# Hybrid RWKV and forgetting-attention transformer block with a gated feed-forward

A Trainium2 kernel in Tile, and a series of changes to it. Each change is traced through the code, then its result is given.

Weights are streamed in by `wload` and split into a high and a low float32r part, and `mm3` forms each product from three matmuls into PSUM. `run` walks the list of projection jobs, loading the next weights before it issues the matmuls of the job before. The longer work, such as the chunked RWKV recurrence in `rwkv_bg`, `forget_gate` and `fox_bg`, is written as generators that `slot` resumes between matmuls, according to a clock kept while the kernel is built. These streams share rings of SBUF tiles by tag (`e`, `z`, `m` and others) and a PSUM ring of tag `aux`; Tile derives all semaphores and hands a slot on once the former tile's accesses are over. The two branches are then gated, merged, added to the input, normalised and passed through the feed-forward part.

## The inputs

The reference program's inputs, by name, type and shape:

~~~text
x: float32 [1, 256, 2048]
meta_tokens: float32 [16, 2048]
norm1_g: float32 [1, 2048]
w_in: float32 [1, 2048, 10704]
rwkv_mu: float32 [1, 3520]
rwkv_w0: float32 [1, 1024]
rwkv_w2: float32 [1, 96, 1024]
rwkv_a0: float32 [1, 1024]
rwkv_a2: float32 [1, 96, 1024]
rwkv_g2: float32 [1, 256, 1024]
rwkv_k_k: float32 [1, 1024]
rwkv_k_a: float32 [1, 1024]
rwkv_r_k: float32 [1, 16, 64]
rwkv_gn_w: float32 [1, 1024]
rwkv_gn_b: float32 [1, 1024]
fox_q_norm_g: float32 [1, 64]
fox_k_norm_g: float32 [1, 64]
fox_f_bias: float32 [1, 16]
w_branch_a: float32 [1, 1024, 2048]
w_branch_b: float32 [1, 1024, 2048]
w_o: float32 [1, 2048, 2048]
norm2_g: float32 [1, 2048]
w_gate_up: float32 [1, 2048, 11264]
w_down: float32 [1, 5632, 2048]
~~~

## The kernel

This version passes the check below. Parts that the changes do not touch are left out, as marked.

~~~python
import math
from contextlib import ExitStack
import concourse.bass as bass
import concourse.tile as tile
from concourse import mybir
from concourse._compat import with_exitstack
from concourse.masks import make_identity
F32 = mybir.dt.float32
F32R = mybir.dt.float32r
I32 = mybir.dt.int32
AF = mybir.ActivationFunctionType
ALU = mybir.AluOpType
AX = mybir.AxisListType
PSUM = bass.MemoryType.PSUM
DRAM = bass.MemoryType.DRAM
P = 128
D = 2048
NMETA = 16
T = 256
L = NMETA + T
HD = 64
W = 1024
DFF = 5632
RMS_EPS = 1e-6
GN_EPS = 64e-5
KAPPA = math.exp(-0.5)
NEG = -1.0e30
KT = D // P
C_FOX = 3520
C_FL = 6592
C_GATE = 6608
RAWB = 3
WB = 3
HOP = 1200
PREP = 3000
LANE = 7000
GAP = 300
LERP = 4000
ZB = 6
STEP = 600
PSM = 3
NORM = 8000
MANUAL = True
EB = 8
AHEAD = 3
GATEB = 3
@with_exitstack
def hybrid_block(ctx, tc, A, out, dbg=None):
    nc = tc.nc
    dbg = dbg or {}
    LANEQ = nc.sync
# ... lines 52 to 54 left out
    def dump(name, ap):
        if name in dbg:
            nc.sync.dma_start(dbg[name], ap)
    cp = ctx.enter_context(tc.tile_pool(name="cp", bufs=1))
    wp = ctx.enter_context(tc.tile_pool(name="wp", bufs=1))
    psm = ctx.enter_context(tc.tile_pool(name="psm", bufs=PSM, space=PSUM))
    psa = ctx.enter_context(tc.tile_pool(name="psa", bufs=8 - PSM, space=PSUM))
    dp = ctx.enter_context(tc.tile_pool(name="dp", bufs=1, space=DRAM))
    def main_ps(name):
        return psm.tile([P, 512], F32, tag="main", name=name)
    def aux_ps(name):
        return psa.tile([P, 512], F32, tag="aux", name=name)
    ident = cp.tile([P, P], F32, tag="ident", name="ident")
    make_identity(nc, ident)
    bones = cp.tile([P, P], F32, tag="bones", name="bones")
    nc.gpsimd.memset(bones, 0.0)
    bsum = cp.tile([P, 2], F32, tag="bsum", name="bsum")
    nc.gpsimd.memset(bsum, 0.0)
    mup = cp.tile([P, P], F32, tag="mup", name="mup")
    moff = {}
    lvls = (16, 32)
    for b in lvls:
        moff[b] = cp.tile([P, HD], F32, tag=f"moff{b}", name=f"moff{b}")
        nc.gpsimd.memset(moff[b], 0.0)
    mask16 = cp.tile([P, 4], F32, tag="mask16", name="mask16")
    nc.gpsimd.memset(mask16, 1.0)
    cmask = cp.tile([P, P], F32, tag="cmask", name="cmask")
# ... lines 82 to 106 left out
    scanm = cp.tile([P, L], F32, tag="scanm", name="scanm")
# ... lines 108 to 110 left out
    ones = cp.tile([P, 1], F32, tag="ones", name="ones")
    nc.gpsimd.memset(ones, 1.0)
    xp_pool = tc.tile_pool(name="xp", bufs=1, reuse_waits="tile")
    xp = xp_pool.__enter__()
    xh = xp.tile([P, KT, L], F32R, tag="xh", name="xh")
    xl = xp.tile([P, KT, L], F32R, tag="xl", name="xl")
    rsb = xp.tile([P, L], F32, tag="rsb", name="rsb")
    lo_pool = tc.tile_pool(name="lo", bufs=1, reuse_waits="tile")
    lo = lo_pool.__enter__()
    y_pool = tc.tile_pool(name="yp", bufs=1, side="right", reuse_waits="tile")
    yp = y_pool.__enter__()
    ya = yp.tile([P, 8, T], F32, tag="ya", name="ya")
    yb = yp.tile([P, 8, T], F32, tag="yb", name="yb")
    fx_pool = tc.tile_pool(name="fx", bufs=1, side="right", reuse_waits="tile")
    fx = fx_pool.__enter__()
    rw_pool = tc.tile_pool(name="rw", bufs=1, side="right", reuse_waits="tile")
    rw = rw_pool.__enter__()
    def et(name):
        return rw.tile([P, 2, L], F32, tag="e", name=name, bufs=EB)
    def ot(name):
        return rw.tile([P, 2, T], F32, tag="o", name=name, bufs=3)
    def mt(name):
        return rw.tile([P, 8, HD], F32, tag="m", name=name, bufs=6)
    def st_(name):
        return rw.tile([P, 2, HD], F32, tag="s", name=name, bufs=6)
    def nkt(name):
        return rw.tile([P, 2, 8, 2 * HD], F32, tag="nk", name=name, bufs=1)
    def bst(tag, name):
        return rw.tile([P, 2, 8, HD], F32, tag=tag, name=name, bufs=1)
    def s2t(name):
        return rw.tile([P, 2, 2, HD], F32, tag="s2", name=name, bufs=4)
    def zt_(name):
        return rw.tile([P, 274], F32, tag="z", name=name, bufs=ZB)
    n1c = cp.tile([P, KT], F32, tag="n1c", name="n1c")
    n1r = s2t("n1r").rearrange("p a b c -> p (a b c)")[:KT, :P]
    nc.sync.dma_start(n1r, A["norm1_g"][0].rearrange("(r c) -> r c", c=P))
    x0 = nkt("x0").rearrange("p h i c -> p (h i c)")
    x1 = [bst(t, f"x1{t}").rearrange("p h i c -> p (h i c)") for t in ("bt", "sv")]
    xm = [et(f"xm{c}").rearrange("p m t -> p (m t)")[:NMETA, :512] for c in range(4)]
    xt = [(x0[:, c * 512:(c + 1) * 512], x1[c // 2][:, (c % 2) * 512:(c % 2 + 1) * 512], xm[c]) for c in range(4)]
    def xload(c):
        for t in range(2):
            nc.sync.dma_start(xt[c][t], x[t * P:(t + 1) * P, c * 512:(c + 1) * 512])
        nc.sync.dma_start(xt[c][2], meta[:, c * 512:(c + 1) * 512])
    xload(0)
    ss1 = cp.tile([P, 3, 4], F32, tag="ss1", name="ss1")
    rs1 = cp.tile([P, 3], F32, tag="rs1", name="rs1")
    ms1 = cp.tile([P, 3], F32, tag="ms1", name="ms1")
    eps1 = cp.tile([P, 3], F32, tag="eps1", name="eps1")
    nc.gpsimd.memset(ss1, 1.0)
    def xT(k):
# ... lines 162 to 168 left out
                                       op0=ALU.mult, op1=ALU.subtract)
        if k % 4 == 3:
            junk = mt(f"junk{c}").rearrange("p i v -> p (i v)")
            for t in range(3):
                n = P if t < 2 else NMETA
                nc.scalar.activation(junk[:n], xt[c][t], AF.Square, accum_out=ss1[:n, t, c:c + 1])
    def rsqrt_steps(pool, dst, src, shape, tag):
        t = pool.tile(shape, F32, tag=tag, name=tag)
        nc.vector.tensor_scalar(dst.bitcast(I32), src.bitcast(I32), -0.5, 1597463007.0,
                                op0=ALU.mult, op1=ALU.add)
        for _ in range(3):
            nc.vector.tensor_tensor(t, dst, dst, op=ALU.mult)
            nc.vector.tensor_tensor(t, t, src, op=ALU.mult)
            nc.vector.tensor_scalar(t, t, -0.5, 1.5, op0=ALU.mult, op1=ALU.add)
            nc.vector.tensor_tensor(dst, dst, t, op=ALU.mult)
            yield STEP
    def rsqrt_small(*args):
        for _ in rsqrt_steps(*args):
            pass
    def rstd1():
        nc.vector.tensor_reduce(ms1, ss1, axis=AX.X, op=ALU.add)
        nc.vector.tensor_scalar(ms1, ms1, 1.0 / D, RMS_EPS, op0=ALU.mult, op1=ALU.add)
        nc.vector.tensor_scalar(eps1, ms1, RMS_EPS, None, op0=ALU.mult)
        rsqrt_small(cp, rs1, ms1, [P, 3], "rst1")
        obs = []
        for t in range(3):
            ob = s2t(f"rb{t}").rearrange("p a b c -> p (a b c)")[:, :P]
            nc.vector.tensor_copy(ob, rs1[:, t:t + 1].to_broadcast([P, P]))
            obs.append(ob)
        def back():
            prb = aux_ps("prb1")[:, :L]
            nc.tensor.transpose(prb[:, 0:NMETA], obs[2][:NMETA], ident[:NMETA, :NMETA])
            for t in range(2):
                nc.tensor.transpose(prb[:, NMETA + t * P:NMETA + (t + 1) * P], obs[t], ident)
            nc.vector.tensor_copy(rsb, prb)
        return back
    vcol = cp.tile([P, P], F32, tag="vcol", name="vcol")
# ... lines 206 to 209 left out
    def vec_rows(name, ap, n):
        rowpos[name] = nrow[0]
        nc.gpsimd.dma_start(vrow[nrow[0]:nrow[0] + n, :], ap.rearrange("(r c) -> r c", c=P))
        nrow[0] += n
    def vec_part(name, pieces):
        r = nrow[0]
        rowpos[name] = r
        for c0, ap in pieces:
            nc.gpsimd.dma_start(vrow[r:r + 1, c0:c0 + ap.shape[0]], ap.rearrange("(o c) -> o c", o=1))
        nrow[0] += 1
    mu = A["rwkv_mu"][0]
# ... lines 221 to 234 left out
    q8 = cp.tile([P, 1], F32, tag="q8", name="q8")
    def vc(name, i=0):
        c = rowpos[name] + i
        return vcol[:, c:c + 1]
    def columns():
        pv = aux_ps("pvec")
        nc.tensor.transpose(pv[:, :P], vrow, ident)
        nc.vector.tensor_copy(vcol, pv[:, :P])
        nc.vector.tensor_scalar(q8, vc("q_g"), HD ** -0.5, None, op0=ALU.mult)
# ... lines 244 to 249 left out
    def wload(parts, n):
        raw = wp.tile([P, 1024], F32, tag="raw", name="raw", bufs=RAWB)
        wh = wp.tile([P, 1024], F32R, tag="wh", name="wh", bufs=WB)
        wl = wp.tile([P, 1024], F32R, tag="wl", name="wl", bufs=WB)
# ... lines 254 to 260 left out
            def v(t):
                return t[:prow, c0:c0 + size].rearrange(f"p ({names}) -> p {names}", **kw)
# ... lines 263 to 269 left out
    ALL = slice(None)
    def kblock(ap):
        return ap.rearrange("(k p) c -> p k c", p=P)
    def mm3(ps, wh, wl, ah, al, first, last):
        nc.tensor.matmul(ps, wh, ah, start=first, stop=False)
        nc.tensor.matmul(ps, wh, al, start=False, stop=False)
        nc.tensor.matmul(ps, wl, ah, start=False, stop=last)
# ... lines 277 to 279 left out
    def spawn(gen, delay):
        streams.append([clock[0] + delay, gen])
    def stage(st):
        try:
            st[0] = clock[0] + (next(st[1]) or HOP)
        except StopIteration:
            streams.remove(st)
    def slot(ns):
        clock[0] += ns
        if clock[0] - clock[1] < GAP:
            return
        clock[1] = clock[0]
        due = [st for st in streams if st[0] <= clock[0]]
        if due:
            stage(min(due, key=lambda st: st[0]))
    def finish_job():
        if pending:
            pending.pop()()
    def run(jobs):
        for load, mul in jobs:
            w = load()
            finish_job()
            pending.append(lambda w=w, mul=mul: mul(w))
    def drain():
        finish_job()
        while streams:
            stage(min(streams, key=lambda st: st[0]))
    def cm_jobs(wap, nk, ah, al, n0, n, post, alloc=None, name="cm"):
        box = []
        def mk(q):
            def load():
                return wload([(P, 0, [4, 256], [((ALL,), kblock(wap[q * 512:(q + 1) * 512, :]))])], 1024)
# ... lines 312 to 325 left out
        return [mk(q) for q in range(nk // 4)]
    def lerp(ps, rows, mucol, dst, full, later=None):
        z = zt_("z")
        d = zt_("zd")
        if full:
            nc.gpsimd.memset(z[:rows, 0:1], 0.0)
            nc.vector.tensor_tensor(z[:rows, 1:1 + L], ps[:rows, :L], rsb[:rows], op=ALU.mult)
            pr, cu, n = z[:rows, 0:L], z[:rows, 1:1 + L], L
        else:
            nc.vector.tensor_tensor(z[:rows, 0:T + 2], ps[:rows, :T + 2], rsb[:rows, NMETA - 2:], op=ALU.mult)
            pr, cu, n = z[:rows, 1:T + 1], z[:rows, 2:T + 2], T
        if later is None:
            nc.vector.tensor_tensor(d[:rows, :n], pr, cu, op=ALU.subtract)
        else:
            nc.gpsimd.tensor_tensor(d[:rows, :n], pr, cu, op=ALU.subtract)
        def finish():
            nc.vector.scalar_tensor_tensor(dst, d[:rows, :n], mucol, cu, op0=ALU.mult, op1=ALU.add)
            if later is not None:
                later.append(1)
            return
            yield
        if later is None:
            next(finish(), None)
        else:
            spawn(finish(), LERP)
    def split(hi, lo_, src):
        nc.scalar.activation(hi, src, AF.Copy)
        nc.vector.tensor_tensor(lo_, src, hi.bitcast(F32), op=ALU.subtract)
    twh = lo.tile([96, L], F32R, tag="twh", name="twh")
    twl = lo.tile([96, L], F32R, tag="twl", name="twl")
    adh = lo.tile([96, L], F32R, tag="adh", name="adh")
    adl = lo.tile([96, L], F32R, tag="adl", name="adl")
    sgh = lo.tile([P, 2, T], F32R, tag="sgh", name="sgh")
    sgl = lo.tile([P, 2, T], F32R, tag="sgl", name="sgl")
    flr = slice(96, 112)
    fl = et("fl")[:, 0, :]
    ncd = dp.tile([16, L], F32, tag="ncd", name="ncd")
    cq = cp.tile([P, 2, 16], F32, tag="cq", name="cq")
# ... lines 364 to 367 left out
            def load():
                w = wload([(P, 0, [2, 464],
                            [((ALL, ALL, slice(0, 192)), kblock(w_in[rs, 3072:3264])),
                             ((ALL, ALL, slice(192, 208)), kblock(w_in[rs, C_FL:C_FL + 16])),
                             ((ALL, ALL, slice(208, 464)), kblock(w_in[rs, 3264:3520]))])], 928)
                if q < 3:
                    xload(q + 1)
                return w
# ... lines 376 to 399 left out
    def lora_post(pw, pa, pg0, pg1):
        tw = zt_("tw")
        lerp(pw, 96, vc("mu_w")[:96], tw[:96, :L], True)
        nc.scalar.activation(tw[:96, :L], tw[:96, :L], AF.Tanh)
        split(twh, twl, tw[:96, :L])
        ad = zt_("ad")
        lerp(pa, 96, vc("mu_a")[:96], ad[:96, :L], True)
        split(adh, adl, ad[:96, :L])
        nc.vector.tensor_tensor(fl[flr, :], pa[flr, :L], rsb[flr], op=ALU.mult)
        nc.vector.tensor_scalar(fl[flr, :], fl[flr, :], vc("mu_a")[flr], None, op0=ALU.add)
        for i, pg in enumerate((pg0, pg1)):
            sg = zt_("sg")
            lerp(pg, P, vc("mu_g", i), sg[:, :T], False)
            nc.scalar.activation(sg[:, :T], sg[:, :T], AF.Sigmoid)
            split(sgh[:, i, :], sgl[:, i, :], sg[:, :T])
    gate_done = []
    def forget_gate():
        fa = zt_("fa")
        fc = et("fc")[:, 0, :]
        nc.scalar.activation(fa[flr, :L], fl[flr, :], AF.Abs)
# ... lines 420 to 424 left out
        dump("fc", fc[flr, :])
        nfc = zt_("nfc")
        nc.vector.tensor_scalar(nfc[flr, :L], fc[flr, :], -1.0, None, op0=ALU.mult)
        nc.sync.dma_start(ncd, nfc[flr, :L])
        yield 2 * PREP
        pcq = aux_ps("pcq")
        for t in range(2):
# ... lines 432 to 435 left out
    def tiles(n):
        return [n - T, n - P] + ([0] if n > T else [])
    def head_sums(sqs, n, name):
        ps = aux_ps(name)
        for i, t0 in enumerate(tiles(n)):
            for m in range(2):
                c = 4 * i + 2 * m
                nc.tensor.matmul(ps[:, c:c + 2], sqs[m][:, t0:t0 + P], bsum, start=True, stop=True)
        return ps[:, :4 * len(tiles(n))]
    def spread(rs, m, n, name):
        tl = tiles(n)
        ex = et(name).rearrange("p m t -> p (m t)")[:, :3 * P].rearrange("p (i c) -> p i c", c=P)
        nc.scalar.activation(ex[:, :len(tl), :].rearrange("p i (h d) -> p i h d", h=2),
                             rs.rearrange("p (i m h) -> p i m h", m=2, h=2)[:, :, m, :].unsqueeze(3).to_broadcast(
                                 [P, len(tl), 2, HD]), AF.Copy)
        def back():
            ps = aux_ps(name)[:, :n]
            for i, t0 in enumerate(tl):
                w = P if i < 2 else NMETA
                nc.tensor.transpose(ps[:, t0:t0 + w], ex[:w, i, :], ident[:w, :w])
            return ps
        return back
    def rwkv_jobs(g):
        c0 = g * 256
        box = {"done": []}
        for nm in ("k", "v", "r"):
            box[nm] = et(f"{nm}{g}")
        jobs = []
        def post(nm, off, full):
            def f(pss):
                for m in range(2):
                    mc = vc("mu", off // P + g * 2 + m)
                    dst = box[nm]
                    lerp(pss[m], P, mc, dst[:, m, :] if full else dst[:, m, :T], full, box["done"])
            return f
        for nm, off, full in (("k", 1024, True), ("v", 2048, True), ("r", 0, False)):
            n0, n = (0, L) if full else (14, T + 2)
            jobs += cm_jobs(w_in[:, off + c0:off + c0 + 256], KT, xh, xl, n0, n, post(nm, off, full), name=f"{nm}{g}")
        def load():
            cs_ = slice(c0, c0 + 256)
            return wload([(96, 0, [2, 256], [((ALL, 0), A["rwkv_w2"][0][:, cs_]), ((ALL, 1), A["rwkv_a2"][0][:, cs_])]),
                          (P, 512, [2, 256], [((ALL,), kblock(A["rwkv_g2"][0][:, cs_]))])], 1024)
        def mul(w):
            (uh, ul), (gh, gl) = w
            gg = box["gg"] = ot(f"gg{g}")
            for m in range(2):
                ms = slice(m * P, (m + 1) * P)
# ... lines 483 to 486 left out
            for nm, i, dh, dl, bname in (("sig", 0, twh, twl, "w0"), ("aa", 1, adh, adl, "a0")):
                dst = box[nm] = et(f"{nm}{g}")
                for m in range(2):
                    ms = slice(m * P, (m + 1) * P)
                    ps = main_ps(f"{nm}{g}{m}")[:, :L]
                    mm3(ps, uh[:, i, ms], ul[:, i, ms], dh, dl, True, True)
                    nc.scalar.activation(dst[:, m, :], ps, AF.Sigmoid, bias=vc(bname, 2 * g + m))
            spawn(rwkv_bg(g, box), HOP)
            if g == 0:
                spawn(forget_gate(), HOP)
        jobs.append((load, mul))
        return jobs
    def hb(h):
        return slice(h * HD, (h + 1) * HD)
    def tok(c):
        return slice(0, HD) if c < 0 else slice(NMETA + c * HD, NMETA + (c + 1) * HD)
    def bcast(ap, n):
        return ap.unsqueeze(1).to_broadcast([P, n, ap.shape[1]])
    blocks = [(m, c) for m in range(2) for c in range(4)]
    def rwkv_bg(g, box):
        kr, vr, rr, sg_, ag, gg = (box[n] for n in ("k", "v", "r", "sig", "aa", "gg"))
        rr = rr[:, :, :T]
        vi = lambda n, m: vc(n, 2 * g + m)
        while len(box["done"]) < 6:
            yield GAP
        kf = et(f"kf{g}")
        sq = et(f"sq{g}")
        for m in range(2):
            nc.vector.tensor_scalar(kf[:, m, :], ag[:, m, :], 1.0, vi("k_a", m), op0=ALU.subtract, op1=ALU.mult)
        nc.vector.scalar_tensor_tensor(kf, kf, 1.0, kr, op0=ALU.add, op1=ALU.mult)
        kk = kr
        for m in range(2):
            nc.scalar.activation(kk[:, m, :], kr[:, m, :], AF.Copy, scale=vi("k_k", m))
        nc.scalar.activation(sq, kk, AF.Square)
        yield PREP
        kn_ = rw.tile([P, 12], F32, tag="kn", name=f"kn{g}", bufs=2)
        kr_ = rw.tile([P, 12], F32, tag="kn", name=f"kr{g}", bufs=2)
        ps = head_sums([sq[:, m, :] for m in range(2)], L, f"ss{g}")
        nc.vector.tensor_scalar(kn_, ps, 1e-24, None, op0=ALU.max)
        yield from rsqrt_steps(rw, kr_, kn_, [P, 12], "kt")
        backs = [spread(kr_, m, L, f"kx{g}{m}") for m in range(2)]
        yield PREP
        for m in range(2):
            nc.vector.tensor_tensor(kk[:, m, :], kk[:, m, :], backs[m](), op=ALU.mult)
        yield
        cs = et(f"cs{g}")
# ... lines 533 to 542 left out
        ar = rw.tile([P, 2, 2, L], F32, tag="ar", name=f"ar{g}", bufs=1)
        nc.vector.scalar_tensor_tensor(ar[:, 0], kk, -1.0, ex, op0=ALU.mult, op1=ALU.mult)
        nc.vector.tensor_tensor(kk, kk, ag, op=ALU.mult)
        bk = rw.tile([P, 2, 4, 2, HD], F32, tag="bk", name=f"bk{g}", bufs=1)
        bk0 = s2t(f"bk0{g}")
        nc.gpsimd.memset(bk0, 0.0)
        def scaled(i, src):
            body = lambda t: t[:, :, NMETA:].rearrange("p m (c t) -> p m c t", t=HD)
            nc.vector.tensor_tensor(bk[:, :, :, i, :], body(src), body(di), op=ALU.mult)
            nc.vector.tensor_tensor(bk0[:, :, i, 0:NMETA], src[:, :, 0:NMETA], di[:, :, 0:NMETA], op=ALU.mult)
        scaled(0, kk)
        nc.vector.tensor_tensor(ar[:, 1, :, NMETA:], rr, dd[:, :, NMETA:], op=ALU.mult)
        dc = rw.tile([P, 2, 4], F32, tag="dc", name=f"dc{g}", bufs=2)
# ... lines 556 to 560 left out
        scaled(1, kf)
        yield PREP
        bo = ot(f"bo{g}")
        for m in range(2):
# ... lines 565 to 567 left out
            nc.gpsimd.tensor_scalar(bo[:, m, :], bo[:, m, :], vi("gn_b", m), None, op0=ALU.add)
        yield PREP
        NK = nkt(f"NK{g}")
        NK0 = s2t(f"NK0{g}")
        for m in range(2):
            pss = [aux_ps(f"mat{g}{m}{h}") for h in range(2)]
            for c in range(4):
                for h in range(2):
                    nc.tensor.matmul(pss[h][:, c * P:(c + 1) * P], bk[hb(h), m, c].rearrange("p x t -> p (x t)"),
                                     ar[hb(h), :, m, tok(c)], start=True, stop=True)
            for h in range(2):
                nc.vector.tensor_tensor(NK[:, h, 4 * m:4 * m + 4, :], pss[h].rearrange("p (c w) -> p c w", w=P),
                                        bcast(mup, 4), op=ALU.mult)
            yield
        pss = [aux_ps(f"mat0{g}{h}") for h in range(2)]
        for m in range(2):
            for h in range(2):
                nc.tensor.matmul(pss[h][:, m * HD:(m + 1) * HD], bk0[hb(h), m].rearrange("p x t -> p (x t)"),
                                 ar[hb(h), 0, m, tok(-1)], start=True, stop=True)
        for h in range(2):
            nc.vector.tensor_tensor(NK0[:, h], pss[h][:, :P].rearrange("p (m w) -> p m w", w=HD),
                                    bcast(mup[:, :HD], 2), op=ALU.mult)
        nd = rw.tile([P, 10, 16], F32, tag="nd", name=f"nd{g}", bufs=1)
        ndt, ndt0 = mt(f"ndt{g}"), st_(f"ndt0{g}")
        for src, tmp, n, at in ((NK, ndt, 8, 0), (NK0, ndt0, 2, 8)):
            for h in range(2):
                nc.vector.tensor_tensor(tmp[hb(h)].rearrange("p i (j t) -> p i j t", t=16),
                                        src[0:HD, h, :, 0:HD].rearrange("p i (j t) -> p i j t", t=16),
                                        mask16[0:HD].unsqueeze(1).unsqueeze(3).to_broadcast([HD, n, 4, 16]), op=ALU.mult)
            nc.vector.tensor_reduce(nd[:, at:at + n, :], tmp.rearrange("p i (j t) -> p i t j", t=16),
                                    axis=AX.X, op=ALU.add)
        d1 = dp.tile([10, 8, 256], F32, tag="d1", name=f"d1{g}", bufs=2)
        d2 = dp.tile([2, 10, 8, 256], F32, tag="d2", name=f"d2{g}", bufs=2)
        ln = rw.tile([80, 256], F32, tag="ln", name=f"ln{g}", bufs=1)
# ... lines 602 to 608 left out
        def batch(fn, name):
            ps = aux_ps(f"{name}{g}")
            for i, (m, c) in enumerate(blocks):
                for h in range(2):
                    fn(ps[hb(h), i * HD:(i + 1) * HD], m, c, h, i)
            return ps.rearrange("p (b w) -> p b w", w=HD)
        NT = mt(f"NT{g}")
        def mat_t(o, m, c, h, i):
            nc.tensor.matmul(o, ar[hb(h), 0, m, tok(c)], bk[hb(h), m, c, 0, :], start=True, stop=True)
        nc.scalar.activation(NT, batch(mat_t, "matT"), AF.Copy)
        yield
        BK, SV = (bst(t, f"{t}{g}") for t in ("bt", "sv"))
# ... lines 621 to 643 left out
        nc.scalar.activation(BK0.rearrange("p h m d -> p m h d"),
                             ps[:, 0:2 * P].rearrange("p (m h d) -> p m h d", h=2, d=HD), AF.Copy)
        nc.scalar.activation(SV0[HD:HD + NMETA].rearrange("p h m d -> p m h d"),
                             ps[:NMETA, 2 * P:].rearrange("p (m h d) -> p m h d", h=2, d=HD), AF.Copy)
        yield
        lx = rw.tile([80, 2, 16, 16], F32, tag="lx", name=f"lx{g}", bufs=1)
        lt = mt(f"lt{g}").rearrange("p i v -> p (i v)")[:80, :256].rearrange("p (s t) -> p s t", t=16)
        lnv = ln.rearrange("p (s t) -> p s t", t=16)
        nc.gpsimd.memset(lx[:, 0], 0.0)
        nc.gpsimd.memset(lx[:, 0].rearrange("p s t -> p (s t)")[:, 0::17], 1.0)
        for s_ in range(15):
            shp = [80, s_ + 1, 15 - s_]
            tv = lt[:, 0:s_ + 1, s_ + 1:]
            xv = lx[:, 0, 0:s_ + 1, s_ + 1:]
            nc.vector.tensor_tensor(tv, lx[:, 0, 0:s_ + 1, s_:s_ + 1].to_broadcast(shp),
                                    lnv[:, s_:s_ + 1, s_ + 1:].to_broadcast(shp), op=ALU.mult)
            nc.vector.tensor_tensor(xv, xv, tv, op=ALU.add)
            if s_ % 3 == 2:
                yield 2 * STEP
        nc.vector.tensor_copy(lx[:, 1], lx[:, 0].rearrange("p s t -> p t s"))
        LANEQ.dma_start(d2.rearrange("x i q e -> (i q) x e"), lx.rearrange("p x s t -> p x (s t)"))
        xd = rw.tile([P, 2, 10, 16], F32, tag="xd", name=f"xd{g}", bufs=1)
        LANEQ.dma_start(xd.rearrange("p x i t -> p (x i) t"), d2.rearrange("x i q (s t) -> (q s) (x i) t", t=16))
        yield LANE
        X, XT = mt(f"X{g}"), mt(f"XT{g}")
        X0 = st_(f"X0{g}")
        for dst, x_, at, n in ((X0, 0, 8, 2), (X, 0, 0, 8), (XT, 1, 0, 8)):
            nc.vector.tensor_tensor(dst.rearrange("p i (j t) -> p i j t", t=16),
                                    xd[:, x_, at:at + n, :].unsqueeze(2).to_broadcast([P, n, 4, 16]),
                                    mask16.unsqueeze(1).unsqueeze(3).to_broadcast([P, n, 4, 16]), op=ALU.mult)
# ... lines 674 to 676 left out
        def step(c, S, BK, SV, NK, X, Y):
            last, first = c == 3, c < 0
            nt = NMETA if first else HD
            ii = lambda m: m if first else m * 4 + c
            mine = slice(0, 2) if first else slice(c, c + 5, 4)
            S0 = S[-1]
            ps = aux_ps(f"rhs{g}{c}")
# ... lines 684 to 686 left out
            R = st_(f"R{g}{c}")
# ... lines 688 to 696 left out
            if not last:
# ... lines 698 to 702 left out
                dcb = dc[:, :, c + 1:c + 2].to_broadcast([P, 2, HD])
                src = pv2(ps)
                if not first:
                    Sa = st_(f"Sa{g}{c}")
                    nc.vector.tensor_tensor(Sa, src, S0, op=ALU.add)
                    src = Sa
                for h in range(2):
                    nc.vector.tensor_tensor(SVm[0:HD, h, c + 1:c + 6:4, :], src[hb(h)], dcb[hb(h)], op=ALU.mult)
                nc.vector.tensor_tensor(S2, src, dcb, op=ALU.mult)
                S.append(S2)
                yield HOP if first else 2 * GAP
            if not first:
                ps = aux_ps(f"y{g}{c}")
# ... lines 716 to 719 left out
                nc.scalar.activation(Y.rearrange("p (m c) v -> p m c v", m=2)[:, :, c, :], pv2(ps), AF.Copy)
                yield HOP if last else HOP - 2 * GAP
        S = [None]
        SVm = SV
        meta_steps = step(-1, S, BK0, SV0, NK0, X0, None)
        for b in (16, 32):
            Pm = mt(f"P{b}{g}")
            def mp(o, m, c, h, i):
                nc.tensor.matmul(o, NT[hb(h), i, :], X[hb(h), i, :], start=True, stop=True)
            def mx(o, m, c, h, i):
                nc.tensor.matmul(o, XT[hb(h), i, :], Pm[hb(h), i, :], start=True, stop=True)
            def mxt(o, m, c, h, i):
                nc.tensor.matmul(o, Pm[hb(h), i, :], XT[hb(h), i, :], start=True, stop=True)
# ... lines 733 to 739 left out
            yield
        yield from meta_steps
        Y = mt(f"Y{g}")
        for c in range(4):
            yield from step(c, S, BK, SV, NK, X, Y)
        s1 = rw.tile([P, 8], F32, tag="g8", name=f"s1{g}", bufs=4)
        s2 = rw.tile([P, 8], F32, tag="g8", name=f"s2{g}", bufs=4)
        nc.vector.tensor_reduce(s1, Y, axis=AX.X, op=ALU.add)
        nc.vector.tensor_scalar(s1, s1, 1.0 / HD, None, op0=ALU.mult)
        nc.vector.tensor_tensor(Y, Y, s1.unsqueeze(2).to_broadcast([P, 8, HD]), op=ALU.subtract)
        ysq = mt(f"ysq{g}")
        nc.scalar.activation(ysq, Y, AF.Square)
        yield
        nc.vector.tensor_reduce(s2, ysq, axis=AX.X, op=ALU.add)
        nc.vector.tensor_scalar(s1, s2, 1.0 / HD, GN_EPS, op0=ALU.mult, op1=ALU.add)
        yield from rsqrt_steps(rw, s2, s1, [P, 8], "gt")
        nc.vector.tensor_tensor(Y, Y, s2.unsqueeze(2).to_broadcast([P, 8, HD]), op=ALU.mult)
        yield NORM
        ps = aux_ps(f"yT{g}")
        for i in range(4):
            nc.tensor.transpose(ps[:, i * P:(i + 1) * P], Y[:, 2 * i:2 * i + 2, :].rearrange("p i v -> p (i v)"), ident)
        yg = ya[:, 2 * g:2 * g + 2, :]
        for cc in range(2):
            for h in range(2):
                dst = yg[hb(h)].rearrange("p m (e f t) -> p m e f t", f=2, t=HD)[:, :, :, cc, :]
                src = ps[hb(cc), :].rearrange("p (m e h t) -> p m e h t", m=2, e=2, h=2)[:, :, :, h, :]
                if h == cc:
                    nc.scalar.activation(dst, src, AF.Copy)
                else:
                    nc.vector.tensor_copy(dst, src)
        for m in range(2):
            nc.vector.scalar_tensor_tensor(yg[:, m, :], yg[:, m, :], vi("gn_w", m), bo[:, m, :],
# ... lines 772 to 774 left out
    def fox_jobs(g):
        c0 = C_FOX + g * 256
        qn = fx.tile([P, 2, T], F32, tag="qn", name=f"qn{g}", bufs=2)
        kn = fx.tile([P, 2, L], F32, tag="kn", name=f"kn{g}", bufs=2)
        vv = fx.tile([P, 2, L], F32, tag="vv", name=f"vv{g}", bufs=1)
        jobs = []
        ready = []
        hs = fx.tile([P, 20], F32, tag="hs", name=f"hs{g}", bufs=2)
        hr = fx.tile([P, 20], F32, tag="hs", name=f"hr{g}", bufs=2)
        done = []
        def sums(sqs, dst, n):
            c = slice(0, 8) if dst is qn else slice(8, 20)
            ps = head_sums(sqs, n, f"fss{g}{n}")
            for i in range(len(tiles(n))):
                nc.vector.tensor_scalar(hs[:, c][:, 4 * i:4 * i + 4], ps[:, 4 * i:4 * i + 4], 1.0 / HD,
                                        eps1[:, i:i + 1], op0=ALU.mult, op1=ALU.add)
            done.append(1)
            return
            yield
        def norms():
            while len(done) < 2:
                yield
            yield from rsqrt_steps(fx, hr, hs, [P, 20], "ht")
            yield
            for dst, c, n in ((qn, slice(0, 8), T), (kn, slice(8, 20), L)):
                backs = [spread(hr[:, c], m, n, f"fx{g}{m}{n}") for m in range(2)]
                yield
                for m in range(2):
                    nc.vector.tensor_tensor(dst[:, m, :], dst[:, m, :], backs[m](), op=ALU.mult)
                yield
            ready.append(1)
        def post(dst, gain, n):
            def f(pss):
                sqs = []
                for m in range(2):
                    ps = pss[m]
                    if gain is None:
                        nc.scalar.activation(dst[:, m, :], ps, AF.Copy)
                        continue
                    sq = fx.tile([P, L], F32, tag="sqf", name=f"sqf{g}", bufs=3)
                    nc.scalar.activation(sq[:, :n], ps, AF.Square)
                    nc.scalar.activation(dst[:, m, :], ps, AF.Copy, scale=gain)
                    sqs.append(sq)
                if gain is None:
                    spawn(fox_bg(g, qn, kn, vv, ready), HOP)
                else:
                    spawn(sums(sqs, dst, n), HOP)
                    if dst is kn:
                        spawn(norms(), PREP)
            return f
        for off, dst, gain, n0, n in ((0, qn, q8, NMETA, T), (1024, kn, vc("k_g"), 0, L), (2048, vv, None, 0, L)):
            jobs += cm_jobs(w_in[:, off + c0:off + c0 + 256], KT, xh, xl, n0, n, post(dst, gain, n), name=f"f{off}{g}")
        return jobs
    def fox_bg(g, qn, kn, vv, ready):
        vt = fx.tile([P, 2, 256], F32, tag="vt", name=f"vt{g}", bufs=1)
        vm = fx.tile([NMETA, 256], F32, tag="vm", name=f"vm{g}", bufs=1)
# ... lines 831 to 841 left out
        yield
        while not ready or not gate_done:
            yield
        po = aux_ps(f"po{g}")
        sums = fx.tile([P, 8], F32, tag="sums", name=f"sums{g}", bufs=2)
# ... lines 847 to 849 left out
        for m in range(2):
            bias = fx.tile([P, 2, L], F32, tag="bias", name=f"bias{g}{m}", bufs=1)
            b1 = fx.tile([P, 2, NMETA + P], F32, tag="b1", name=f"b1{g}{m}", bufs=1)
# ... lines 853 to 862 left out
            for t in range(2):
# ... lines 864 to 867 left out
                for h in range(2):
                    s = fx.tile([P, L], F32, tag="s", name=f"s{g}{m}{h}{t}", bufs=4)
                    nm = fx.tile([P, 1], F32, tag="nm", name=f"nm{g}{m}{h}{t}", bufs=4)
# ... lines 871 to 880 left out
            for h in range(2):
# ... lines 882 to 889 left out
                pT = fx.tile([P, 3 * P], F32, tag="pT", name=f"pT{g}{hd}", bufs=2)
# ... lines 891 to 893 left out
            pM = fx.tile([NMETA, 4 * P], F32, tag="pM", name=f"pM{g}{m}", bufs=1)
# ... lines 895 to 906 left out
        yt = fx.tile([P, 8, HD], F32, tag="vt", name=f"yt{g}", bufs=1)
# ... lines 908 to 926 left out
    zgd = dp.tile([8, P, 2, 2, T], F32, tag="zgd", name="zgd")
    def gate_tile(j):
        if j not in gates:
            gates[j] = gt.tile([P, 2, 2, T], F32, tag="gate", name=f"gate{j}", bufs=GATEB)
        return gates[j]
    def gate_jobs():
        j, b = todo.pop(0)
        def post(pss):
            for m in range(2):
                if gt is None:
                    z = zt_("zg")[:, :T]
                    nc.scalar.activation(z, pss[m], AF.Copy)
                    nc.scalar.dma_start(zgd[j, :, b, m, :], z)
                    spilled.add((j, b))
                else:
                    nc.scalar.activation(gate_tile(j)[:, b, m, :], pss[m], AF.Copy)
# ... lines 943 to 951 left out
    gt_pool = tc.tile_pool(name="gt", bufs=1, reuse_waits="tile")
    gt = gt_pool.__enter__()
    ys_pool = tc.tile_pool(name="ys", bufs=1, side="right", reuse_waits="tile")
    ys = ys_pool.__enter__()
    yah = ys.tile([P, 8, T], F32R, tag="yah", name="yah")
    yal = ys.tile([P, 8, T], F32R, tag="yal", name="yal")
    ybh = ys.tile([P, 8, T], F32R, tag="ybh", name="ybh")
    ybl = ys.tile([P, 8, T], F32R, tag="ybl", name="ybl")
    mg_pool = tc.tile_pool(name="mg", bufs=1, side="right", reuse_waits="tile")
    mgp = mg_pool.__enter__()
    mgh = mgp.tile([P, KT, T], F32R, tag="mgh", name="mgh")
    mgl = mgp.tile([P, KT, T], F32R, tag="mgl", name="mgl")
    def split_group(g):
        for hi, lo_, src in ((yah, yal, ya), (ybh, ybl, yb)):
            gs = slice(2 * g, 2 * g + 2)
            split(hi[:, gs], lo_[:, gs], src[:, gs])
    def branch_jobs(j):
# ... lines 969 to 973 left out
        def post(b):
            def f(pss):
                if b == 0:
                    tf = tl.rearrange("p b m t -> p (b m) t")
                    nc.vector.tensor_tensor(tf, tf, bcast(rsb[:, NMETA:], 4), op=ALU.mult)
                    nc.scalar.activation(tl, tl, AF.Sigmoid)
                for m in range(2):
                    nc.vector.tensor_tensor(tl[:, b, m, :], pss[m], tl[:, b, m, :], op=ALU.mult)
                if b == 1:
                    nc.vector.tensor_tensor(tl[:, 0], tl[:, 0], tl[:, 1], op=ALU.add)
                    split(mgh[:, 2 * j:2 * j + 2, :], mgl[:, 2 * j:2 * j + 2, :], tl[:, 0])
            return f
# ... lines 986 to 1003 left out
    hp_pool = tc.tile_pool(name="hp", bufs=1, reuse_waits="tile")
    hp = hp_pool.__enter__()
    hh = hp.tile([P, 2, D], F32, tag="hh", name="hh")
    hth = hp.tile([P, KT, T], F32R, tag="hth", name="hth")
    htl = hp.tile([P, KT, T], F32R, tag="htl", name="htl")
    ss2 = hp.tile([P, 2, 4], F32, tag="ss2", name="ss2")
    rs2 = hp.tile([P, 2], F32, tag="rs2", name="rs2")
    rsb2 = hp.tile([P, T], F32, tag="rsb2", name="rsb2")
# ... lines 1012 to 1014 left out
            def load():
                return wload([(P, 0, [2, 512], [((ALL,), kblock(wap[q * 256:(q + 1) * 256, :]))])], 1024)
# ... lines 1017 to 1032 left out
    for j in range(4):
        js = slice(j * 512, (j + 1) * 512)
        nc.sync.dma_start(hh[:, :, js], x[:, js].rearrange("(t p) c -> p t c", p=P))
        def post(pss, j=j, js=js):
            for t in range(2):
                nc.vector.tensor_tensor(hh[:, t, js], pss[t], hh[:, t, js], op=ALU.add)
                jk = hp.tile([P, 512], F32, tag="jk", name=f"jk{j}{t}", bufs=2)
                nc.scalar.activation(jk, hh[:, t, js], AF.Square, accum_out=ss2[:, t, j:j + 1])
            for k in range(4 * j, 4 * j + 4):
                pt = aux_ps(f"hT{k}")[:, :T]
                for t in range(2):
                    nc.tensor.transpose(pt[:, t * P:(t + 1) * P], hh[:, t, k * P:(k + 1) * P], ident)
                tmp = hp.tile([P, T], F32, tag="htmp", name=f"htmp{k}", bufs=3)
                nc.vector.tensor_scalar(tmp, pt, vc("n2", k), None, op0=ALU.mult)
                split(hth[:, k, :], htl[:, k, :], tmp)
# ... lines 1048 to 1050 left out
    ms2 = hp.tile([P, 2], F32, tag="ms2", name="ms2")
# ... lines 1052 to 1054 left out
    for t in range(2):
        ob = hp.tile([P, P], F32, tag="ob", name=f"ob{t}", bufs=2)
# ... lines 1057 to 1063 left out
    ap_pool = tc.tile_pool(name="ap", bufs=1, side="right", reuse_waits="tile")
    acp = ap_pool.__enter__()
    NF = DFF // P
    ach = acp.tile([P, NF, T], F32R, tag="ach", name="ach")
    acl = acp.tile([P, NF, T], F32R, tag="acl", name="acl")
    wgu = A["w_gate_up"][0]
    for j in range(DFF // 256):
        ga = hp.tile([P, 2, T], F32, tag="ga", name=f"ga{j}", bufs=2)
        ub = hp.tile([P, 2, T], F32, tag="ub", name=f"ub{j}", bufs=2)
        def post_gate(pss, ga=ga):
            for m in range(2):
                nc.vector.tensor_tensor(ga[:, m, :], pss[m], rsb2, op=ALU.mult)
            nc.scalar.activation(ga, ga, AF.Silu)
        def post_up(pss, ga=ga, ub=ub, j=j):
            for m in range(2):
                nc.vector.tensor_tensor(ub[:, m, :], pss[m], rsb2, op=ALU.mult)
            nc.vector.tensor_tensor(ub, ub, ga, op=ALU.mult)
            split(ach[:, 2 * j:2 * j + 2, :], acl[:, 2 * j:2 * j + 2, :], ub)
# ... lines 1082 to 1085 left out
    for j in range(4):
        js = slice(j * 512, (j + 1) * 512)
        def post(pss, js=js):
            for t in range(2):
                nc.vector.tensor_tensor(hh[:, t, js], pss[t], hh[:, t, js], op=ALU.add)
            nc.sync.dma_start(out[0][:, js].rearrange("(t p) c -> p t c", p=P), hh[:, :, js])
# ... lines 1092 to 1095 left out
_INS = ['x', 'meta_tokens', 'norm1_g', 'w_in', 'rwkv_mu', 'rwkv_w0', 'rwkv_w2', 'rwkv_a0', 'rwkv_a2',
        'rwkv_g2', 'rwkv_k_k', 'rwkv_k_a', 'rwkv_r_k', 'rwkv_gn_w', 'rwkv_gn_b', 'fox_q_norm_g',
        'fox_k_norm_g', 'fox_f_bias', 'w_branch_a', 'w_branch_b', 'w_o', 'norm2_g', 'w_gate_up', 'w_down']
def kernel(**inputs):
# ... lines 1100 to 1106 left out
    for name in _INS:
        a = _np.ascontiguousarray(inputs[name])
        arrays[f"in_{name}_dram"] = a
        aps[name] = nc.dram_tensor(f"in_{name}_dram", a.shape, _mybir.dt.from_np(a.dtype), kind="ExternalInput").ap()
    out = nc.dram_tensor("out_0_dram", (1, T, D), _mybir.dt.float32, kind="ExternalOutput").ap()
# ... lines 1112 to 1116 left out
~~~

## The check

Each version is built for the chip and then run in the instruction-level simulator with its race detector on. The run must end, and the outputs must be finite and agree with the reference within bounds. A version can fail by a data race (a PSUM bank conflict among them), a semaphore race, a deadlock, NaN or inf, wrong values, a read of memory that it has not written, or a refusal by the build. The simulator fills memory that was never written with NaN and refuses most reads of bytes that still belong to an earlier tile. Tile gives a tile its slot at its first write; tiles of one tag take their slots in the order in which the code first writes them, while other ready work may be reordered; a deadlock over slots is found when the kernel is built.

## Change 1, to the kernel above

~~~diff
--- before.py
+++ after.py
@@ -31,17 +31,17 @@
 C_GATE = 6608
 RAWB = 3
 WB = 3
-HOP = 1200
+HOP = 1500
 PREP = 3000
-LANE = 7000
+LANE = 9000
 GAP = 300
 LERP = 4000
-ZB = 6
+ZB = 4
 STEP = 600
 PSM = 3
-NORM = 8000
+NORM = 4000
 MANUAL = True
-EB = 8
+EB = 9
 AHEAD = 3
 GATEB = 3
 @with_exitstack
~~~

The change sets `HOP` to 1500, `LANE` to 9000, `NORM` to 4000, `ZB` to 4 and `EB` to 9. Two things are to be checked: whether each tile of tag `z` is first written only after the code has issued the `finish()` reads of the tile four before it, and whether each tile of tag `e` follows the last read of the tile nine before it.

Each `lerp` call in `rwkv_jobs` takes two tiles of tag `z`, named `z` and `zd`, and a post calls it for `m` 0 and 1. The `r` post of group 0 therefore fills 4 of 4 slots. Their last reads stand in `finish()`, spawned with `LERP` = 4000. The next job, `mul`, spawns `forget_gate()` with `HOP` = 1500, so `nc.scalar.activation(fa[flr, :L], fl[flr, :], AF.Abs)` is issued before them, and `fa` is a fifth `z` tile.

Late reads alone would only delay `fa`, since ready work may be reordered. But `finish()` is also the first write of `r0`, a tile of tag `e`, and `forget_gate` writes `fc`, also of tag `e`, earlier in the code. Nine `e` slots do not change that: first writes of one tag keep the code's order.

So `fa` waits for a `z` slot, all four wait for `finish()`, its `r0` waits for `fc`, and `fc` is worked out from `fa`. The circle is closed when the kernel is built.

Verdict: it deadlocks.

Result: the version deadlocked.

~~~text
DeadlockException: Deadlock detected!
Tile lx1_3398 (needed by I-3400, InstMemset from kernel.py::652) is waiting for a slot of tag 'lx' of pool 'rw' (bufs=1); all of that tag's slots are held by lx0_1833.
Tile fa_1134 (needed by I-1136, InstActivation from kernel.py::419) is waiting for a slot of tag 'z' of pool 'rw' (bufs=4); all of that tag's slots are held by z_1050, z_1054, zd_1051, zd_1055.
Tile wh_1338 (needed by I-1341, InstActivation from kernel.py::265) is waiting for a slot of tag 'wh' (without tag= or offset=, a tile's tag is its name) of pool 'wp' (bufs=3); all of that tag's slots are held by wh_1191, wh_1221, wh_1289.
[cut]
~~~

## Change 2, to the kernel above

~~~diff
--- before.py
+++ after.py
@@ -41,7 +41,7 @@
 PSM = 3
 NORM = 8000
 MANUAL = True
-EB = 8
+EB = 9
 AHEAD = 3
 GATEB = 3
 @with_exitstack
@@ -140,7 +140,7 @@
     def s2t(name):
         return rw.tile([P, 2, 2, HD], F32, tag="s2", name=name, bufs=4)
     def zt_(name):
-        return rw.tile([P, 274], F32, tag="z", name=name, bufs=ZB)
+        return rw.tile([P, 274], F32, tag="z", name=name, bufs=4)
     n1c = cp.tile([P, KT], F32, tag="n1c", name="n1c")
     n1r = s2t("n1r").rearrange("p a b c -> p (a b c)")[:KT, :P]
     nc.sync.dma_start(n1r, A["norm1_g"][0].rearrange("(r c) -> r c", c=P))
@@ -172,7 +172,7 @@
             for t in range(3):
                 n = P if t < 2 else NMETA
                 nc.scalar.activation(junk[:n], xt[c][t], AF.Square, accum_out=ss1[:n, t, c:c + 1])
-    def rsqrt_steps(pool, dst, src, shape, tag):
+    def rsqrt_small(pool, dst, src, shape, tag):
         t = pool.tile(shape, F32, tag=tag, name=tag)
         nc.vector.tensor_scalar(dst.bitcast(I32), src.bitcast(I32), -0.5, 1597463007.0,
                                 op0=ALU.mult, op1=ALU.add)
@@ -181,10 +181,6 @@
             nc.vector.tensor_tensor(t, t, src, op=ALU.mult)
             nc.vector.tensor_scalar(t, t, -0.5, 1.5, op0=ALU.mult, op1=ALU.add)
             nc.vector.tensor_tensor(dst, dst, t, op=ALU.mult)
-            yield STEP
-    def rsqrt_small(*args):
-        for _ in rsqrt_steps(*args):
-            pass
     def rstd1():
         nc.vector.tensor_reduce(ms1, ss1, axis=AX.X, op=ALU.add)
         nc.vector.tensor_scalar(ms1, ms1, 1.0 / D, RMS_EPS, op0=ALU.mult, op1=ALU.add)
@@ -523,7 +519,7 @@
         kr_ = rw.tile([P, 12], F32, tag="kn", name=f"kr{g}", bufs=2)
         ps = head_sums([sq[:, m, :] for m in range(2)], L, f"ss{g}")
         nc.vector.tensor_scalar(kn_, ps, 1e-24, None, op0=ALU.max)
-        yield from rsqrt_steps(rw, kr_, kn_, [P, 12], "kt")
+        rsqrt_small(rw, kr_, kn_, [P, 12], "kt")
         backs = [spread(kr_, m, L, f"kx{g}{m}") for m in range(2)]
         yield PREP
         for m in range(2):
@@ -752,7 +748,7 @@
         yield
         nc.vector.tensor_reduce(s2, ysq, axis=AX.X, op=ALU.add)
         nc.vector.tensor_scalar(s1, s2, 1.0 / HD, GN_EPS, op0=ALU.mult, op1=ALU.add)
-        yield from rsqrt_steps(rw, s2, s1, [P, 8], "gt")
+        rsqrt_small(rw, s2, s1, [P, 8], "gt")
         nc.vector.tensor_tensor(Y, Y, s2.unsqueeze(2).to_broadcast([P, 8, HD]), op=ALU.mult)
         yield NORM
         ps = aux_ps(f"yT{g}")
@@ -794,7 +790,7 @@
         def norms():
             while len(done) < 2:
                 yield
-            yield from rsqrt_steps(fx, hr, hs, [P, 20], "ht")
+            rsqrt_small(fx, hr, hs, [P, 20], "ht")
             yield
             for dst, c, n in ((qn, slice(0, 8), T), (kn, slice(8, 20), L)):
                 backs = [spread(hr[:, c], m, n, f"fx{g}{m}{n}") for m in range(2)]
~~~

The change raises `EB` to 9, fixes the `z` ring at four buffers, and replaces the generator `rsqrt_steps` with `rsqrt_small`, which never yields. Two things are to be checked: whether every `z` slot's deferred `finish()` reads are issued before the tile four later is first written, and whether `rwkv_bg` and `norms`, resuming earlier, still take `e` slots only after their former tiles' last reads.

The `z` ring is now `bufs=4`. The `r` post of group 0 runs `lerp` twice, and each call takes a `z` and a `zd`, so 2 × 2 = 4 slots are held until two `finish()` streams run, due `LERP` = 4000 after the post. `mul`, the job that follows, spawns `forget_gate()` with `HOP` = 1200. Its first instruction writes `fa` by `AF.Abs`, ahead of both `finish()` calls in the code, and `fa` needs a fifth slot.

The `finish()` instruction reads `d` and `cu` and writes `dst`, here the first write of `r0` in tag `e`. `forget_gate` has by then written `fc`, another `e` tile, and one tag keeps code order. `fa` waits for `finish()`, `finish()` waits for `fc`, and `fc` is derived from `fa`: no member of the circle can go.

The non-yielding `rsqrt_small` plays no part. `rwkv_bg` sits in `while len(box["done"]) < 6:` with four entries from `k` and `v`, and the ninth `e` slot lifts no ordering.

Verdict: it deadlocks.

Result: the version deadlocked.

~~~text
DeadlockException: Deadlock detected!
Tile lx1_3290 (needed by I-3292, InstMemset from kernel.py::648) is waiting for a slot of tag 'lx' of pool 'rw' (bufs=1); all of that tag's slots are held by lx0_1734.
Tile fa_1131 (needed by I-1133, InstActivation from kernel.py::415) is waiting for a slot of tag 'z' of pool 'rw' (bufs=4); all of that tag's slots are held by z_1050, z_1054, zd_1051, zd_1055.
Tile wh_1346 (needed by I-1349, InstActivation from kernel.py::261) is waiting for a slot of tag 'wh' (without tag= or offset=, a tile's tag is its name) of pool 'wp' (bufs=3); all of that tag's slots are held by wh_1191, wh_1225, wh_1289.
[cut]
~~~

## Change 3, to the kernel above

~~~diff
--- before.py
+++ after.py
@@ -647,7 +647,7 @@
                              ps[:NMETA, 2 * P:].rearrange("p (m h d) -> p m h d", h=2, d=HD), AF.Copy)
         yield
         lx = rw.tile([80, 2, 16, 16], F32, tag="lx", name=f"lx{g}", bufs=1)
-        lt = mt(f"lt{g}").rearrange("p i v -> p (i v)")[:80, :256].rearrange("p (s t) -> p s t", t=16)
+        lt = zt_(f"lt{g}")[:80, :256].rearrange("p (s t) -> p s t", t=16)
         lnv = ln.rearrange("p (s t) -> p s t", t=16)
         nc.gpsimd.memset(lx[:, 0], 0.0)
         nc.gpsimd.memset(lx[:, 0].rearrange("p s t -> p (s t)")[:, 0::17], 1.0)
@@ -658,8 +658,6 @@
             nc.vector.tensor_tensor(tv, lx[:, 0, 0:s_ + 1, s_:s_ + 1].to_broadcast(shp),
                                     lnv[:, s_:s_ + 1, s_ + 1:].to_broadcast(shp), op=ALU.mult)
             nc.vector.tensor_tensor(xv, xv, tv, op=ALU.add)
-            if s_ % 3 == 2:
-                yield 2 * STEP
         nc.vector.tensor_copy(lx[:, 1], lx[:, 0].rearrange("p s t -> p t s"))
         LANEQ.dma_start(d2.rearrange("x i q e -> (i q) x e"), lx.rearrange("p x s t -> p x (s t)"))
         xd = rw.tile([P, 2, 10, 16], F32, tag="xd", name=f"xd{g}", bufs=1)
~~~

The change takes `lt` from the `z` ring instead of the `m` ring and removes the yields inside the fifteen-step loop. Two things are to be checked: whether the `z` slot that `lt` receives has all reads of its former tile, including those in a deferred `finish()`, issued before `lt` is first written, and whether the shifted `m` ring still gives each tile a slot whose reads come earlier.

`lt` uses 80 × 256 of a [P, 274] tile. In the lines shown, the `z` tiles with deferred reads come from `lerp` with `later`: one post makes 2 × 2 = 4, leaving two of six slots, and `zg` is read by the `dma_start` on the line under its write. If a second post fills the ring, `lt` waits on `finish()`, which reads `d` and `cu` and writes a `k`, `v` or `r` tile of tag `e`. The `e` tiles `kf`, `sq` and `cs` stand above `lt`, and no printed line of `rwkv_bg` below it reads an `e` tile, so `finish()` does not wait for `lt`. Without the yields, each `tv` is read by the `xv` line after it and the fifteen steps form one stage, so in the code no other `z` tile's first write stands between the first write and the last read of `lt`.

A group's `m` order, in the lines shown, is now `ndt`, `NT`, `X`, `XT`, two `Pm`, `Y`, `ysq`. `ndt` is read by the `tensor_reduce` under it. The level loop needs `NT`, `X`, `XT` and its `Pm`: 4 of 6. Afterwards `X` and `Y` remain, and a following group's four make six. Removing five waits of 1200 issues these reads about 6000 sooner, while the next group's `ndt` precedes its own loop.

Verdict: it passes the check.

Result: the version passed the check.

## Change 4, to the kernel above

~~~diff
--- before.py
+++ after.py
@@ -41,7 +41,7 @@
 PSM = 3
 NORM = 8000
 MANUAL = True
-EB = 8
+EB = 9
 AHEAD = 3
 GATEB = 3
 @with_exitstack
@@ -140,7 +140,7 @@
     def s2t(name):
         return rw.tile([P, 2, 2, HD], F32, tag="s2", name=name, bufs=4)
     def zt_(name):
-        return rw.tile([P, 274], F32, tag="z", name=name, bufs=ZB)
+        return rw.tile([P, 274], F32, tag="z", name=name, bufs=4)
     n1c = cp.tile([P, KT], F32, tag="n1c", name="n1c")
     n1r = s2t("n1r").rearrange("p a b c -> p (a b c)")[:KT, :P]
     nc.sync.dma_start(n1r, A["norm1_g"][0].rearrange("(r c) -> r c", c=P))
~~~

The change raises `EB` from 8 to 9 and gives the `z` ring four buffers in place of `ZB`, which is 6. Two things are to be checked: whether the `finish()` reads of `d` and `cu` are issued before the `z` tile four later is first written, and whether each tile of tag `e` is first written after the last read of the tile nine before it.

`lerp` with `later` leaves its `z` and `zd` to be read by a spawned `finish()`, due `LERP` = 4000 later. A post does this for two values of `m`, so the `r` post of group 0 occupies four tiles, and `bufs=4` is the whole ring. The following job, `mul`, spawns `forget_gate()` with `HOP` = 1200, which takes `fa` from the same ring and writes it with `AF.Abs` before either `finish()` is issued.

An `e` tile has 2 × 272 × 4 = 2176 bytes per partition and two `z` tiles have 2 × 1096 = 2192, so the pool does not grow. A ninth `e` slot leaves the order of first writes as the code has it: `fc`, written in `forget_gate`, comes before `r0`, whose first write is the `scalar_tensor_tensor` in `finish()`.

That order closes a circle. `fa` needs one of four held `z` slots. Each is freed only by a `finish()` that writes `r0`. `r0` must follow `fc`. `fc` is computed from `fa`. Reordering other ready work breaks none of these four links.

Verdict: it deadlocks.

Result: the version deadlocked.

~~~text
DeadlockException: Deadlock detected!
Tile lx1_3315 (needed by I-3317, InstMemset from kernel.py::652) is waiting for a slot of tag 'lx' of pool 'rw' (bufs=1); all of that tag's slots are held by lx0_1759.
Tile fa_1131 (needed by I-1133, InstActivation from kernel.py::419) is waiting for a slot of tag 'z' of pool 'rw' (bufs=4); all of that tag's slots are held by z_1050, z_1054, zd_1051, zd_1055.
Tile wh_1338 (needed by I-1341, InstActivation from kernel.py::265) is waiting for a slot of tag 'wh' (without tag= or offset=, a tile's tag is its name) of pool 'wp' (bufs=3); all of that tag's slots are held by wh_1191, wh_1225, wh_1289.
[cut]
~~~
